# A change to a kernel

A Trainium2 kernel in Tile. Each change is traced through the code before it is run; then its result is given, and at the end why.

## The inputs

From the reference program:

~~~python
D_MODEL = 1024
BATCH = 1
SEQ = 1024
DEPTH = 2
GRID_W = 64
CTX_LEN = 256
Q_BLOCK = 128
ROPE_THETA = 10000.0
EPS = 1e-6
N_MOD = 6
MLA_HEADS = 8
MLA_NOPE = 64
MLA_ROPE = 32
MLA_V = 64
MLA_Q_RANK = 384
MLA_KV_RANK = 256
POOL_WINDOWS = (2, 4, 8, 16)
POOL_WIDTH = 512
POOL_GROUP = POOL_WIDTH // len(POOL_WINDOWS)
MIX0_IN = MLA_Q_RANK + MLA_KV_RANK + MLA_ROPE + POOL_WIDTH
MIX0_OUT = MLA_HEADS * MLA_V + POOL_WIDTH
GQA_HEADS = 8
GQA_KV_HEADS = 2
GQA_HEAD_DIM = 128
GQA_GROUP = GQA_HEADS // GQA_KV_HEADS
GQA_Q_W = GQA_HEADS * GQA_HEAD_DIM
GQA_KV_W = GQA_KV_HEADS * GQA_HEAD_DIM
D_FF = 2816
CONV_W = 3
N_EVEN = (DEPTH + 1) // 2
N_ODD = DEPTH // 2
kernel_name = 'hybrid_mla_pool_gqa_convffn_dit'
_drawn_inputs = setup_inputs
def setup_inputs(seed: int = 0) -> dict:
    key = jax.random.key(seed)
    ks = iter(jax.random.split(key, 32))
    D = D_MODEL
    def normal(shape, scale=1.0):
        return jax.random.normal(next(ks), shape, jnp.float32) * scale
    def gain(shape):
        return 1.0 + 0.05 * normal(shape)
    return {
        'x': normal((BATCH, SEQ, D)),
        'c': normal((BATCH, D)),
        'ctx': normal((BATCH, CTX_LEN, D)),
        'c_ctx': normal((D,)),
        'w_mod': normal((DEPTH, D, N_MOD * D), D ** -0.5),
        'b_mod': normal((DEPTH, N_MOD * D), 0.02),
        'mix0_w_in': normal((N_EVEN, D, MIX0_IN), D ** -0.5),
        'mla_g_q': gain((N_EVEN, MLA_Q_RANK)),
        'mla_w_uq': normal((N_EVEN, MLA_Q_RANK, MLA_HEADS * (MLA_NOPE + MLA_ROPE)), MLA_Q_RANK ** -0.5),
        'mla_g_kv': gain((N_EVEN, MLA_KV_RANK)),
        'mla_w_uk': normal((N_EVEN, MLA_KV_RANK, MLA_HEADS * MLA_NOPE), MLA_KV_RANK ** -0.5),
        'mla_w_uv': normal((N_EVEN, MLA_KV_RANK, MLA_HEADS * MLA_V), MLA_KV_RANK ** -0.5),
        'pool_w': normal((N_EVEN, len(POOL_WINDOWS), POOL_GROUP, POOL_GROUP), POOL_GROUP ** -0.5),
        'pool_scale': gain((N_EVEN, POOL_WIDTH)),
        'mix0_w_out': normal((N_EVEN, MIX0_OUT, D), MIX0_OUT ** -0.5),
        'gqa_w_in': normal((N_ODD, D, GQA_Q_W + 2 * GQA_KV_W), D ** -0.5),
        'gqa_g_q': gain((N_ODD, GQA_HEAD_DIM)),
        'gqa_g_k': gain((N_ODD, GQA_HEAD_DIM)),
        'gqa_w_out': normal((N_ODD, GQA_Q_W, D), GQA_Q_W ** -0.5),
        'ffn_w_up': normal((DEPTH, D, 2 * D_FF), D ** -0.5),
        'ffn_conv_w': normal((DEPTH, CONV_W, D_FF), CONV_W ** -0.5),
        'ffn_conv_b': normal((DEPTH, D_FF), 0.02),
        'ffn_w_down': normal((DEPTH, D_FF, D), D_FF ** -0.5),
        'g_final': gain((D,)),
    }
def setup_inputs(seed=0):
    import zlib
    import numpy as np
    out = dict(_drawn_inputs(seed))
    spreads = {}
    factors = {'ctx': 3.414,
     'mla_g_q': 8.0,
     'mla_g_kv': 5.288,
     'gqa_g_q': 8.0,
     'gqa_g_k': 8.0,
     'ffn_conv_b': 5.111}
    for name, (base, spread) in spreads.items():
        noise = np.random.default_rng([zlib.crc32(name.encode()), seed]).standard_normal(out[name].shape)
        drawn = base * np.exp(spread * noise) if base else spread * noise
        out[name] = __import__('jax').numpy.asarray(drawn.astype(out[name].dtype))
    for name, factor in factors.items():
        out[name] = (out[name] * factor).astype(out[name].dtype)
    return out
~~~

## The kernel

This version passes the check below. Parts that the changes do not touch are left out, as marked.

~~~python
from itertools import cycle, repeat
import numpy as np
import concourse.bass as bass
import concourse.tile as tile
from concourse import mybir
F32 = mybir.dt.float32
F32R = mybir.dt.float32r
BF16 = mybir.dt.bfloat16
AF = mybir.ActivationFunctionType
ALU = mybir.AluOpType
AX = mybir.AxisListType
PSUM = bass.MemoryType.PSUM
# ... lines 13 to 27 left out
ENGINES = {mybir.EngineType.PE, mybir.EngineType.DVE, mybir.EngineType.Activation, mybir.EngineType.Pool}
CH = {0: (0, 512), 1: (512, 512), 2: (1024, 256)}
# ... lines 30 to 32 left out
def f32(ap):
    return ap.bitcast(F32)
def backbone(tc, a):
    nc = tc.nc
    V, S, P, PE, dma = nc.vector, nc.scalar, nc.gpsimd, nc.tensor, nc.sync
    live = []
    def pool(name, bufs, side, space=None):
# ... lines 40 to 44 left out
        live.append(cm)
# ... lines 46 to 49 left out
    def mm3(out, pairs, first=True, last=True):
        n = 3 * len(pairs)
        i = 0
        for (wh, wl), (xh, xl) in pairs:
            for w, x in ((wh, xh), (wh, xl), (wl, xh)):
                PE.matmul(out, w, x, start=first and i == 0, stop=last and i == n - 1)
# ... lines 56 to 70 left out
    wpool, _ = pool("w", 1, "left")
    def wload(src, n=1024, p=None, tag="w", bufs=2, halves=True):
        p = p or wpool
        raw = wpool.tile([128, 1024], F32, name="raw", tag="raw", bufs=2)
        dma.dma_start(raw[:, :n], src)
        def split(act=False, later=False, small=None):
            hi, lo = [p.tile([128, 1024], F32R, name=f"w{z}", tag=tag + z if halves else tag, bufs=bufs) for z in "hl"]
            if small is not None:
                small += small_split(hi, lo, raw, n)
                return hi, lo
            def low(eng=V):
                eng.tensor_sub(lo[:, :n], raw[:, :n], f32(hi[:, :n]))
                return hi, lo
            if act:
                S.copy(hi[:, :n], raw[:, :n])
            else:
                P.tensor_scalar(out=hi[:, :n], in0=raw[:, :n], scalar1=1.0, scalar2=0.0, op0=ALU.mult, op1=ALU.add)
            return low if later else low()
        return split
# ... lines 90 to 95 left out
    def wsplit(src, n=1024, **kw):
        return wload(src, n, **kw)()
    def wk(w, k, m0=0, m1=128):
        return tuple(x[:, k * 128 + m0 : k * 128 + m1] for x in w)
    class Tmp:
        def __init__(self, p, **bufs):
            self.p, self.bufs, self.turn = p, bufs, {}
        def also(self, p, *tags):
            self.turn = {t: [p] + [self.p] * self.bufs[t] for t in tags}
        def __call__(self, tag, n, dt=F32):
# ... lines 106 to 108 left out
            if tag in self.turn:
                p = self.turn[tag].pop(0)
                self.turn[tag].append(p)
# ... lines 112 to 114 left out
        def pair(self, n):
            return self("hi", n, F32R), self("lo", n, F32R)
    def newton(v, ss, n, width, tmp, dst):
        S.activation(v, ss, AF.Identity, scale=1.0 / width, bias=epst[:, 0:1])
        ln = tmp("y", n)
        S.activation(ln, v, AF.Ln)
        S.activation(dst, ln, AF.Exp, scale=-0.5)
# ... lines 122 to 126 left out
    def add_squares(xs, n, tmp, eng=None, acc=None):
        for j, x in enumerate(xs):
# ... lines 129 to 136 left out
    def squares(xs, n, tmp, eng=None, acc=None):
        acc = add_squares(xs, n, tmp, eng, acc)
        hi, lo = tmp.pair(n)
        S.copy(hi, acc)
        V.tensor_sub(lo, acc, f32(hi))
        return acc, hi, lo
    def total(sq, n, psb):
        _, hi, lo = sq
        bank = psb("ss")[:, :n]
        PE.matmul(bank, ones, hi, start=True, stop=False)
        PE.matmul(bank, ones, lo, start=False, stop=True)
# ... lines 148 to 156 left out
    def modulate(xs, r, n, m, first, tmp, dsts):
        for k, (x, dst) in enumerate(zip(xs, dsts)):
            for f in modulate1(k, x, r, n, m, first, tmp, dst):
                f()
    def modulate1(k, x, r, n, m, first, tmp, dst, pool=True, tag=None):
        even = k % 2 == 0 or not pool
        hi, lo = dst
# ... lines 164 to 166 left out
        def scale():
            t.append(tmp(tag or ("y" if even else "z"), n))
# ... lines 169 to 173 left out
        def high():
            if even:
                S.activation(hi, t[0], AF.Identity, bias=sh)
            else:
                S.copy(hi, t[0])
# ... lines 179 to 195 left out
    def load_silc(tile_of):
        sil = []
        for w in (0, 1):
            sil.append(tile_of(f"silc{w}"))
            dma.dma_start(sil[w], d_sil[w].partition_broadcast(128))
        return sil
    def mod_load(l, n, k, wm=None):
        if wm is None:
            wm = wpool.tile([128, D], F32, name="wm", tag="raw", bufs=2)
        dma.dma_start(wm, a["wmod"][l, n * 8 + k])
        return wm
    def mod_cols(l, n, k, whos, wm=None, spare="y"):
        i = n * 8 + k
        wm = wm or mod_load(l, n, k)
        for j, w in enumerate(whos):
# ... lines 211 to 224 left out
    def raw_of(mt, c):
        c0, n = CH[c]
        if mt > 6:
            if (mt, "row") not in raws:
                raws[mt, "row"] = row(1, name="raw")
# ... lines 230 to 247 left out
    def alloc_h(p, c, bufs):
        n = CH[c][1]
# ... lines 250 to 260 left out
    tmp = Tmp(xp, x=2, y=2, z=2, hi=2, lo=2, r=2, mrow=1)
# ... lines 262 to 264 left out
    def getw(i, **kw):
        if i < len(order) and order[i] not in win:
            win[order[i]] = wload(a["win0"][order[i]], **kw)
    def split(mt):
        if mt in win and callable(win[mt]):
            win[mt] = win[mt](mt not in (4, 5, 6))
    prows = {}
    def evac(mt, c, b):
        if mt < 4 and mt not in prows:
            prow = prows[mt] = row(0, name="prow")
            V.memset(prow[:, 0:PADL], 0.0)
            V.memset(prow[:, PADL + NLAT : PADC], 0.0)
            V.memset(prow[:, PADC + NCTX : PADW], 0.0)
        c0, n = CH[c]
        if mt < 4:
            o = PADL + c0 if c < 2 else PADC
            S.copy(prows[mt][:, o : o + n], b)
        elif mt < 9:
            S.copy(raw_of(mt, c), b)
        else:
            return rope_eo(b[0:32], b[32:64], c, lambda i, z: d_kr[z, 16 * i : 16 * i + 16, c0 : c0 + n], 32, 16)
    def mm_part(mt, c):
        b = psb()[:, : CH[c][1]]
        mm3(b, [(wk(win[mt], k), H[c][k]) for k in range(8)])
        return b
    def part(mt, c):
        evac(mt, c, mm_part(mt, c))
    def load_x(c):
        c0, n = CH[c]
        xin[c] = []
        for k in range(8):
            if k % 2 == 0:
                if c == 2:
                    t2 = xp.tile([128, 512], F32, name="xin", tag="xin", bufs=4)
                    dma.dma_start(t2, a["xc"][:, k : k + 2, :])
                elif c == 0 or k < 4:
                    t2 = row(k // 2 % 2, name="xin")
            if c == 1 and k > 3:
                xin[c].append(hp.tile([128, 512], F32, name="xin", tag="h", bufs=40))
                dma.dma_start(xin[c][k], a["xl"][k, :, c0 : c0 + n])
                continue
            t = t2[:, k % 2 * n : k % 2 * n + n]
            if c < 2:
                dma.dma_start(t, a["xl"][k, :, c0 : c0 + n])
            xin[c].append(t)
    def load_mod(n, half):
        res = []
        for k in range(8):
            res.append(hp.tile([128, 512], F32, name="wn", tag="h", bufs=40))
            dma.dma_start(res[-1], a["wmodn"][n, half, k])
        return res
    def mod_rows(ws):
        b = psb("mod")[:2]
        for k in range(8):
            PE.matmul(b, scol[:, k, :], ws[k], start=k == 0, stop=k == 7)
        t = tmp("mrow", 512)[:2]
        S.copy(t, b)
        return t
    def mod_turn(n, half, t, one):
        b = psb("turn")
        for m in range(4):
            PE.transpose(b[:, 2 * m : 2 * m + 2], t[:, m * 128 : m * 128 + 128], ident[:2, :2])
        i = n * 8 + half * 4
        b = b[:, :8].rearrange("p (m w) -> p m w", w=2)
        for w in (0, 1):
            V.scalar_tensor_tensor(out=mod[0, w][:, i : i + 4], in0=b[:, :, w], scalar=one, in1=bmod[:, 0, i : i + 4], op0=ALU.add, op1=ALU.add)
# ... lines 331 to 333 left out
    def shifted(c, ks):
        n, m = CH[c][1], mod[0, c // 2]
# ... lines 336 to 347 left out
    scol = cpool.tile([128, 8, 2], F32, name="scol")
    dma.dma_start(scol, a["ccol"])
    srow = wpool.tile([128, 1024], F32, name="srow", tag="raw", bufs=2)[:2]
    dma.dma_start(srow, a["cvec"])
    S.activation(scol, scol, AF.Silu)
# ... lines 353 to 356 left out
    dma.dma_start(ident, a["ident"])
    dma.dma_start(bmod, a["bmod"])
    g10 = load_mod(1, 0)
    dma.dma_start(d_sil, srow)
    getw(0)
    getw(1)
# ... lines 363 to 369 left out
    mod_turn(0, 0, t0, 0.0)
    mod_turn(1, 0, t1, 1.0)
    shifted(0, range(4))
    split(4)
    split(5)
    getw(2, p=xp, tag="w", bufs=1)
    load_x(2)
    load_x(1)
    for t, nm in ((cols, "cols"), (convw, "convw")):
        dma.dma_start(t, a[nm])
    def parts(mts, c, ks, banks):
        for k in ks:
            for mt in mts:
                if mt not in banks:
                    banks[mt] = psb()[:, : CH[c][1]]
                mm3(banks[mt], [(wk(win[mt], k), H[c][k])], first=k == 0, last=k == 7)
        if ks[-1] == 7:
            for mt in mts:
                evac(mt, c, banks[mt])
    t0 = mod_rows(g01)
    bk = {}
    parts((4, 5), 0, range(4), bk)
    mod_turn(0, 1, t0, 0.0)
    split(6)
# ... lines 394 to 399 left out
    parts((6,), 0, range(4), bk)
    mod_turn(1, 1, t1, 1.0)
# ... lines 402 to 405 left out
    parts((4, 5, 6), 0, range(4, 6), bk)
# ... lines 407 to 409 left out
    parts((4, 5, 6), 0, range(6, 8), bk)
# ... lines 411 to 415 left out
    parts((4, 5, 6), 2, range(8), {})
    parts((4, 5, 6), 1, range(8), {})
# ... lines 418 to 421 left out
    tmp = Tmp(tp, x=3, y=2, hi=2, lo=2, r=1)
    edge = tp.tile([128, 4, 16], F32, name="edge")
    dma.dma_start(edge, a["edge"])
    rt = tp.tile([128, 2, NLAT], F32, name="rt")
    dma.dma_start(rt, a["rt"])
# ... lines 427 to 430 left out
    ph = tp.tile([128, 512], F32R, name="ph")
    pl = tp.tile([128, 512], F32R, name="pl")
    class LowRank:
        def __init__(self, mts, width, gcol, c):
            self.mts, self.width, self.gcol, self.c, self.n = mts, width, gcol, c, CH[c][1]
            self.xs = [raw_of(mt, c) for mt in mts]
            self.sq = squares(self.xs, self.n, tmp, V)
        def sum(self):
            self.ss = total(self.sq, self.n, psb)
        def root(self):
            self.r = tmp("r", self.n)
            self.rest = newton(self.sq[0], self.ss, self.n, self.width, tmp, self.r)
        def apply(self):
            self.rest()
            parts = low_of(self.mts, self.c)
            for i, (x, (hi, lo)) in enumerate(zip(self.xs, parts)):
                V.scalar_tensor_tensor(out=x, in0=x, scalar=cols[:, self.gcol + i : self.gcol + i + 1], in1=self.r, op0=ALU.mult, op1=ALU.mult)
                S.copy(hi, x)
            for x, (hi, lo) in zip(self.xs, parts):
                V.tensor_sub(lo, x, f32(hi))
    def rope_eo(e, o, c, dst, rows, keep, eng=P):
        c0, n = CH[c]
        if c < 2:
            cs, sn = rt[:rows, 0, c0 : c0 + n], rt[:rows, 1, c0 : c0 + n]
            res = []
            for x, y, op in ((e, o, ALU.subtract), (o, e, ALU.add)):
                r, r2 = tmp("x", n)[:rows], tmp("y", n)[:rows]
                V.tensor_mul(r, x, cs)
                V.tensor_mul(r2, y, sn)
                eng.tensor_tensor(out=r, in0=r, in1=r2, op=op)
                res.append(r)
        else:
            res = [e, o]
        def rest():
            ps = [[t[:rows] for t in tmp.pair(n)] for _ in res]
            for r, (hi, _) in zip(res, ps):
                S.copy(hi, r)
            for i, (r, (hi, lo)) in enumerate(zip(res, ps)):
                V.tensor_sub(lo, r, f32(hi))
                dma.dma_start(dst(i, 0), f32(hi[:keep]))
                dma.dma_start(dst(i, 1), f32(lo[:keep]))
        return rest
    class PoolOut:
        def __init__(self, g):
            self.g, self.x, self.b = g, {}, {}
# ... lines 476 to 482 stand in the diff
            self.b[c] = psb()[:, : CH[c][1]]
            mm3(self.b[c], [(wk((ph, pl), self.g), self.x[c])])
# ... lines 485 to 491 stand in the diff
            dma.dma_start(d_po[self.g, 1, :, c0 : c0 + n], f32(lo))
    wqk = {}
    def qk(j, bank):
        res = []
        for x, (src, k0, nk) in enumerate(((Q, 0, 3), (KV, 3, 2))):
            for c in (2, 0, 1):
                def piece(x=x, src=src, k0=k0, nk=nk, c=c):
                    c0, n = CH[c]
                    b = bank()[:, :n]
                    mm3(b, [(wk(wqk[j], k0 + k), low[src[k], c]) for k in range(nk)])
                    parts = []
                    for i in (0, 1):
                        hi, lo = [t[0:64, c0 : c0 + n] for t in heads[(2 * j + i) % 3][x]]
                        parts.append((b[i * 64 : i * 64 + 64, :], hi, lo))
                    for r, hi, _ in parts:
                        S.copy(hi, r)
                    for r, hi, lo in parts:
                        V.tensor_sub(lo, r, f32(hi))
                    if x == 0 and c == 2:
                        for i in (0, 1):
                            h = 2 * j + i
                            for z, t in enumerate(heads[h % 3][x]):
                                dma.dma_start(f32(t[64:80, :]), d_qr[z, h * 16 : h * 16 + 16, :])
                                dma.dma_start(f32(t[80:96, :]), d_qr[2 + z, h * 16 : h * 16 + 16, :])
                res.append(piece)
        return res
    def window(mt):
        prow = prows[mt]
        wd = WINDOWS[mt]
        cur, step = prow, 1
        while step < wd:
            h0 = 1 if step == 1 else step // 2
            nxt = row(1, name="psum")
            if step == 1:
                P.tensor_add(nxt[:, 1:PADW], prow[:, 0 : PADW - 1], prow[:, 1:PADW])
                lo_, hi_ = 1, PADW
            else:
                P.tensor_add(nxt[:, lo_ + h0 : hi_ - h0], cur[:, lo_ : hi_ - 2 * h0], cur[:, lo_ + 2 * h0 : hi_])
                lo_, hi_ = lo_ + h0, hi_ - h0
            cur, step = nxt, step * 2
        def rest():
            for s0, n in ((PADL, NLAT), (PADC, NCTX)):
                V.tensor_mul(cur[:, s0 : s0 + 8], cur[:, s0 : s0 + 8], edge[:, mt, 0:8])
                V.tensor_mul(cur[:, s0 + n - 8 : s0 + n], cur[:, s0 + n - 8 : s0 + n], edge[:, mt, 8:16])
                V.scalar_tensor_tensor(
                    out=prow[:, s0 : s0 + n], in0=cur[:, s0 : s0 + n], scalar=1.0 / wd, in1=prow[:, s0 : s0 + n],
                    op0=ALU.mult, op1=ALU.subtract,
                )
# ... lines 540 to 555 stand in the diff
    def bg():
        if loaded:
            loaded.pop(0)()
        if jobs:
            j = jobs.pop(0)
            wm = mod_load(*j, tp.tile([128, D], F32, name="wm", tag="wm", bufs=1))
            loaded.append(lambda: mod_cols(*j, (0, 1), wm))
    in_order = tc.manual_schedule(engines=ENGINES)
    in_order.__enter__()
    getw(3)
    split(7)
    getw(4)
# ... lines 568 to 620 stand in the diff
            stream.pop(0)()
    fs = {}
    def eo(c):
        c0, n = CH[c]
        xs = [low[mt, c] for mt in Q]
        e, o = psb()[:, :n], psb()[:, :n]
        mm3(e, [(wk(weo, k), xs[k]) for k in range(3)])
        mm3(o, [(wk(weo, 3 + k), xs[k]) for k in range(3)])
# ... lines 629 to 644 stand in the diff
    bg()
    part(2, 0)
    steps()
    weo = weo(True)
    bg()
    part(2, 2)
# ... lines 651 to 714 stand in the diff
    heads = {i: [[kqp.tile([128, T], F32R, name=f"{x}{i}{z}") for z in "hl"] for x in "qk"] for i in (2, 0, 1)}
    for _, k in heads.values():
        for z in (0, 1):
# ... lines 718 to 744 stand in the diff
    in_order.__exit__(None, None, None)
    close_tp()
    close_modp()
    ap, close_ap = pool("att0", 1, "right")
    vt = [ap.tile([128, 8, 128], F32R, name=f"v{t}") for t in range(10)]
    d_al = tc.dram_tile([3, 128, T], F32, name="d_al")
    class Attn:
        def __init__(self, p, psp, half, prob):
            self.p, self.ps, self.half, self.prob = p, psp, half, prob
            self.now, self.exps, self.early, self.units, self.late, self.fill = 0, [], [], [], [], []
        def bank(self, tag="S"):
            return self.ps.tile([128, 512], F32, name=tag, tag=tag, bufs={"S": 4, "T": 3}[tag])
        def slot(self, scores=None):
            self.now += 1
            todo = scores() if scores else ()
            early, self.early = self.early, []
            for f in early:
                f()
            if self.exps and self.exps[0][0] < self.now:
                _, n, f = self.exps.pop(0)
                f()
                if n < 512 and self.exps and self.exps[0][0] < self.now and self.exps[0][1] < 512:
                    self.exps.pop(0)[2]()
            for f in todo:
                f()
            first = self.units.pop(0)[1]() if self.units and self.units[0][0]() else None
            if len(self.late) >= LATE or (first is None and self.late):
                self.late.pop(0)()
            if first:
                self.late.append(first)
            if self.fill:
                self.fill.pop(0)()
# ... lines 777 to 779 left out
        def stage(self, qat, kh, kl, q0, lat, sc, *weigh):
            plan = [[(0, 0)], [(0, 512)], [(0, 1024), (1, 1024)], [(1, 0)], [(1, 512)]] if lat else [[(0, 1024), (1, 1024)]]
            rows = [self.Row(self, i, 3 if lat else 1, *sc(i)) for i in (0, 1)]
            if not lat:
                pc = wpool.tile([128, 1024], F32, name="pc", tag="raw", bufs=2)
                for i in (0, 1):
                    rows[i].p = pc[:, i * NCTX : i * NCTX + NCTX]
            for pieces in plan:
                def scores(pieces=pieces):
                    t = self.bank()
                    todo = []
                    for n, (i, kc) in enumerate(pieces):
# ... lines 792 to 794 left out
                        PE.matmul(o, qh, kh[:, ks], start=True, stop=False)
                        PE.matmul(o, qh, kl[:, ks], start=False, stop=False)
                        PE.matmul(o, ql, kh[:, ks], start=False, stop=True)
                        todo.append(lambda r=rows[i], o=o, kc=kc: r.piece(o, kc))
# ... lines 799 to 801 left out
        class Row:
            def __init__(self, at, i, n, scale, neg):
                self.at, self.i, self.n, self.scale, self.neg = at, i, n, scale, neg
                self.parts, self.ready = [], None
# ... lines 806 to 808 left out
            def piece(self, s, kc):
                mx, n, at = self.mx, self.n, self.at
                j = len(self.parts)
                self.parts.append((s, kc))
# ... lines 813 to 821 left out
                parts = self.parts if self.i == 0 else sorted(self.parts, key=lambda x: x[0].shape[-1])
                for j, (s, kc) in enumerate(parts):
                    at.exps.append((at.now, s.shape[-1], lambda s=s, kc=kc, j=j: self.exp(s, kc, j)))
            def exp(self, s, kc, j):
# ... lines 826 to 829 left out
                if j == self.n - 1:
                    self.at.early.append(self.normalise)
# ... lines 832 to 838 left out
        def weigh(self, rows, kts, pv, done):
# ... lines 840 to 843 left out
            for u in range(0, n, 2):
                def first(u=u):
                    tb = self.bank("T")
                    for j in (0, 1):
                        for i in (0, 1):
                            c = (u + j) * 128
                            PE.transpose(tb[:, (2 * j + i) * 128 : (2 * j + i) * 128 + 128], rows[i].p[:, c : c + 128], ident)
                    hi, lo = self.half("th"), self.half("tl")
                    S.copy(hi, tb)
                    V.tensor_sub(lo, tb, f32(hi))
                    def second():
                        if u == 0:
                            out.append(self.ps.tile([128, 256], F32, name="pv", tag="pv", bufs=1))
                        for j in (0, 1):
# ... lines 858 to 860 left out
                            for x, (st, mv) in enumerate(ops):
                                PE.matmul(out[0], st, mv, start=(u + j == 0 and x == 0), stop=(u + j == n - 1 and x == len(ops) - 1))
# ... lines 863 to 865 left out
                self.units.append((ready, first))
    def vpart(t, bank):
        t0 = t % 4 * 128
        b = bank()
        mm3(b, [(tuple(x[:, t0 : t0 + 128] for x in low[KV[k], t // 4]), tuple(x[:, k * 512 : k * 512 + 512] for x in wv)) for k in range(2)])
        b4 = b.rearrange("p (h d) -> p h d", d=64)
        his = [vt[t][:, par::2, par * 64 : par * 64 + 64] for par in (0, 1)]
        for par in (0, 1):
            S.copy(his[par], b4[:, par::2, :])
# ... lines 875 to 883 left out
    def prob():
        ring.append(ring.pop(0))
        return ring[-1][:, :T]
    HB = 40
    class Ring:
        def __init__(self):
            self.pools = [(cqp, "low", 25)]
            self.turn = {"h": cycle([0] * 25 + [1] * 15), "q": repeat(0)}
            self.turn.update((n, repeat(0)) for n in ("qh", "ql", "r", "th", "tl", "vo"))
            self.turn.update((n, iter([1] * 7 + [0] * 9)) for n in ("oh", "ol"))
        def tile(self, shape, dt, name, tag, bufs):
            p, tag, n = self.pools[next(self.turn[name])]
            return p.tile(shape, dt, name=name, tag=tag, bufs=n)
# ... lines 897 to 900 left out
    at.fill += [lambda t=t: vpart(t, lambda: at.bank("T")) for t in range(NV, 10)]
    A = {}
    def operand(c, k):
        hi, lo = A[c][k]
        src = f32(lo) if k < 3 else al[:, CH[c][0] : CH[c][0] + CH[c][1]]
        if k < 3:
            dma.dma_start(src, d_al[k, :, CH[c][0] : CH[c][0] + CH[c][1]])
        return small_split(hi, lo, src, CH[c][1])
    def operands(c):
        c0, n = CH[c]
        A[c] = alloc_h(hp, c, HB)
        for k in range(4, 8):
            for z, t in enumerate(A[c][k]):
                dma.dma_start(f32(t), d_po[k - 4, z, :, c0 : c0 + n])
        return [f for k in range(3) for f in operand(c, k)]
    class Out:
        def __init__(self, l, ws, groups, ops, ks):
            self.l, self.ws, self.ops, self.ks = l, ws, ops, ks
            self.jobs = [(cs, mt) for cs in groups for mt in range(8)]
            self.w, self.b = {}, {}
        def load(self, i):
            if i < len(self.jobs):
                self.w[i] = wload(self.ws[self.jobs[i][1]])
        def split(self, i, act=False, **kw):
            if i < len(self.jobs):
                self.w[i] = self.w[i](act, **kw)
        def some(self, i, c, bank, u, n):
            if u == 0:
                self.b[i, c] = bank()[:, : CH[c][1]]
            mm3(self.b[i, c], [(wk(self.w[i], k), self.ops[c][k]) for k in self.ks[u : u + n]], first=u == 0, last=u + n == 8)
        def product(self, i):
            for c in self.jobs[i][0]:
                self.some(i, c, psb, 0, 8)
# ... lines 934 to 938 left out
    for h in range(8):
        j, i = h // 2, h % 2
        if i == 0:
            if j < 3:
                wqk[j + 1] = wload(a["wqk"][j + 1], 640)
                at.fill += [lambda: None] * 4
                wqk[j + 1] = wqk[j + 1](small=at.fill)
            else:
                out0.load(0)
                at.fill += [lambda: None] * 4
                out0.split(0, small=at.fill)
        elif j < 3:
            at.fill += qk(j + 1, lambda: at.bank("T"))
        else:
            out0.load(1)
            out0.split(1, small=at.fill)
        def pv(t, h=h):
            return (vt[t][:, h, :],)
        def done(q0, last, i=i, j=j):
            def f(out):
                d0, s0 = i * 64, 64 - i * 64
                t = ap.tile([128, 256], F32, name="vo", tag="vo", bufs=1)
                S.copy(t, out)
# ... lines 962 to 964 left out
                if last and i == 1 and j < 3:
                    dma.dma_start(d_al[j], al[:, :T])
                    if j == 2:
                        at.fill += operands(0) + operands(2)
                if i == 1 and j == 3 and q0 in (256, 1024):
                    at.fill[:0] = [lambda fs=operand(q0 // 512, 3): [f() for f in fs]]
# ... lines 971 to 979 left out
    at.fill[:0] = [lambda i=i, c=c, u=u: out0.some(i, c, at.bank, u, 2) for i in (0, 1) for c in (0, 2) for u in (0, 2, 4, 6)]
    at.flush()
    while at.fill:
        at.fill.pop(0)()
# ... lines 984 to 989 left out
    for k in range(8):
        dma.dma_start(xl[k], a["xl"][k])
        if k == 0:
            dma.dma_start(xc, a["xc"])
    out0.load(2)
    hp2, _ = pool("h", 1, "left")
    hp.pools.append((hp2, "h", 15))
    keep, close_keep = pool("keep", 1, "right")
    silc = load_silc(lambda name: keep.tile([128, D], F32, name=name, tag="wx", bufs=2))
    def xs_of(c):
        c0, n = CH[c]
# ... lines 1001 to 1004 left out
    def project(ws, groups, ops, l, first, ks):
        jobs = [(g, mt) for g in range(len(groups)) for mt in range(8)]
        got = {0: first}
        def get(i):
            if i < len(jobs) and i not in got:
                got[i] = wsplit(ws[jobs[i][1]])
        for i, (g, mt) in enumerate(jobs):
            for q, c in enumerate(groups[g]):
                n = CH[c][1]
# ... lines 1014 to 1022 left out
    tmp = Tmp(np_, x=3, y=2, z=1, hi=1, lo=1)
    H = {}
    KS = (0, 2, 1, 4, 3, 6, 5, 7)
    class Norm:
        def __init__(self, l, c, first):
            self.c, self.n, self.first, self.i, self.fresh, self.late = c, CH[c][1], first, 0, {}, []
            self.m = mod[l, 1 if c == 2 else 0]
        def add(self, eng=None, tile_of=None, lag=False):
# ... lines 1031 to 1035 left out
            else:
                sq = (tile_of or tmp)("y", self.n)
                S.activation(sq, x, AF.Square)
                self.late.append(lambda e=eng or (V if self.i > 5 else P): e.tensor_add(self.acc, self.acc, sq))
# ... lines 1040 to 1042 left out
        def flush(self):
            while self.late:
                self.late.pop()()
        def split(self):
            self.flush()
            self.sq = (self.acc,) + tmp.pair(self.n)
            S.copy(self.sq[1], self.acc)
            V.tensor_sub(self.sq[2], self.acc, f32(self.sq[1]))
        def total(self):
            self.ss = total(self.sq, self.n, psb)
        def root(self):
            self.r = tmp("r", self.n)
            self.rest = newton(self.acc, self.ss, self.n, D, tmp, self.r)
# ... lines 1056 to 1060 left out
        def quick(self):
            s = {f"{x}{k}": f for k in range(8) for x, f in zip("abc", self.mod(k, k in (1, 3)))}
            for x in "a1 a0 b0 a2 c0 b2 a4 c2 b1 b4 a6 c4 c1 a3 b6 a5 c6 b5 a7 c5 b7 b3 c7 c3".split():
                s[x]()
        def mods(self, between=(), pool=True, ks=range(8), tags=(None,)):
            between = list(between)
            a, b, c = zip(*[self.mod(k, pool, None if pool and k % 2 else tags[k // 2 % len(tags)]) for k in ks])
            if not pool:
                for k in range(len(ks) + 1):
                    if between:
                        between.pop(0)()
# ... lines 1072 to 1075 left out
            for f in plan:
                if f:
                    f()
                elif between:
                    between.pop(0)()
            for f in between:
                f()
    def normed(l, c, first):
        H[c] = alloc_h(hp, c, HB)
        n = CH[c][1]
        modulate(xs_of(c), norm(xs_of(c), n, tmp, psb), n, mod[l, 1 if c == 2 else 0], first, tmp, H[c])
    def ffn(l, chunks, mods, start, finish):
# ... lines 1088 to 1092 left out
        def load(f, s):
            if f < NF and (f, s) not in W:
                W[f, s] = wload(a["wup"][l, 2 * f + s])
        def up(f, s):
            load(f, s)
# ... lines 1098 to 1104 left out
        def ahead(c):
            early[c] = psb("g")[:, : CH[c][1]]
            mm3(early[c], [(wk(W[1, 0], k), H[c][k]) for k in range(8)])
        def load_ahead():
            W[1, 0] = wload(a["wup"][l, 2], p=dp, tag="dn")
        for f in range(NF):
# ... lines 1111 to 1115 left out
            us, ts = {}, {}
            gs = {}
            def gate(c, ks=range(8)):
                n = CH[c][1]
                if f == 1 and c in early:
                    S.copy(g[:, G0[c] : G0[c] + n], early[c])
# ... lines 1122 to 1129 left out
                S.copy(g[:, G0[c] : G0[c] + n], b)
            def upper(c):
                n = CH[c][1]
                us[c] = psb("u")[:, :n]
                mm3(us[c], [(wk(W[f, 1], k), H[c][k]) for k in range(8)])
            def conv(c):
                n, o = CH[c][1], G0[c]
# ... lines 1137 to 1142 left out
                ts[c] = t2
            def mix(c):
                c0, n = CH[c]
                if c not in ts:
                    conv(c)
                s = fp.tile([128, 512], F32, name="s", tag="t", bufs=1)[:, :n]
                V.tensor_mul(s, ts[c], us[c])
                hi, lo = (x[:, c0 : c0 + n] for x in acts[f])
                S.copy(hi, s)
                V.tensor_sub(lo, s, f32(hi))
            def product(c, d, c0=None, n=None, b=None):
                if n is None:
                    c0, n = CH[c]
                b = psb("d")[:, :n] if b is None else b
                mm3(b, [(wk(W[e, 2], d), tuple(x[:, c0 : c0 + n] for x in acts[e])) for e in (f - 1, f)])
                def update():
                    x = xc[:, d, :] if c == 2 else xl[d][:, c0 : c0 + n]
                    m = mod[l, 1 if c == 2 else 0]
                    V.scalar_tensor_tensor(out=x, in0=b, scalar=m[:, 40 + d : 41 + d], in1=x, op0=ALU.mult, op1=ALU.add)
                return update
            if f == 0:
                start(gate, upper, conv, mix, lambda: down(f), load, up, mods, lambda: dp.tile([128, D], F32, name="wm", tag="dnh", bufs=2), load_ahead, ahead)
                continue
            if f == NF - 1:
                finish(gate, upper, conv, mix, lambda: down(f), product, lambda _, n: fp.tile([128, 1284], F32, name="sq", tag="g", bufs=2)[:, :n])
                break
            if 2 in chunks:
                gate(0); up(f + 1, 0); gate(2); upper(0); upper(2); mix(2)
                down(f)
                for _ in range(4 if f % 2 == 0 else EXTRA if f == 1 else 0):
                    if mods:
                        mod_cols(*mods.pop(0))
# ... lines 1175 to 1179 left out
            for _ in range(0 if f % 2 else 4):
                if mods:
                    mod_cols(*mods.pop(0))
            if f % 2 == 1:
                for c in chunks:
                    for d in range(8):
                        product(c, d)()
# ... lines 1187 to 1191 left out
    def windows(o, ends):
        def window(i, pair=None, *fs):
            if i < 15:
                o.split(i + 1, True, later=True)
            o.load(i + 2)
            if i > 8:
                o.update(i - 1, 1)
            if pair:
                n, k = pair
                (a, b, c), (a1, b1, c1) = n.mod(k, tag="hi" if k % 4 else "lo"), n.mod(k + 1)
# ... lines 1202 to 1204 left out
            while ends:
                ends.pop(0)()
            if pair:
                a1()
                b()
                ends.extend((b1, c, c1))
# ... lines 1211 to 1213 left out
    def start0(gate, upper, conv, mix, down, load, up, mods, wm_tile, *_):
# ... lines 1215 to 1217 left out
        todo = [(0, 4, k, (0, 1)) for k in range(8)] + [mods.pop(0) for _ in range(3)]
        def mod_next():
            if wms:
                mod_cols(*wms.pop(0), "hi")
            while todo and len(wms) < 2:
                j = todo.pop(0)
                wms.append((*j, mod_load(*j[:3], wm_tile())))
# ... lines 1225 to 1228 left out
        for i in range(8):
            if i == 0:
                o.split(2, True)
                o.load(3)
                o.product(2)
            if i > 2:
                o.product(i)
                o.split(i + 1, True)
                o.load(i + 2)
            if i == 1:
                o.split(3, True)
                o.load(4)
# ... lines 1241 to 1244 left out
            for _ in range(4 if i > 2 else 0):
                if lasts:
                    lasts.pop(0)()
            for _ in range((0, 1, 2, 2, 2, 2, 0, 0)[i]):
                mod_next()
        n0.split()
# ... lines 1251 to 1255 left out
        n0.root()
        n2.split()
# ... lines 1258 to 1263 left out
        n2.root()
        ends.append(n2.rest)
# ... lines 1266 to 1272 left out
        ):
            o.product(i)
            window(i, *fs)
            if i > 12:
                load(0, i - 13)
        o.product(15)
# ... lines 1279 to 1283 left out
        n1.split()
# ... lines 1285 to 1288 left out
        n1.root()
# ... lines 1290 to 1293 left out
        load(1, 0)
# ... lines 1295 to 1299 left out
        load(1, 1)
# ... lines 1301 to 1304 left out
        for _ in range(5 - EXTRA):
            mod_cols(*mods.pop(0))
        regions[-1].__exit__(None, None, None)
    def finish0(gate, upper, conv, mix, down, product, spare):
        regions.append(tc.manual_schedule(engines=ENGINES))
# ... lines 1310 to 1314 left out
        wx["k"] = wload(a["win1"][8], p=keep, tag="wx", halves=False)
# ... lines 1316 to 1320 left out
        wx["v0"] = wload(a["wv1"][0])
# ... lines 1322 to 1324 left out
        wx["v1"] = wload(a["wv1"][1])
        upper(2)
        for d in range(8):
            product(0, d)()
# ... lines 1329 to 1334 left out
        n0.split()
# ... lines 1336 to 1338 left out
        for d in range(0, 8, 2):
            b = psb("d")
            ups2 += [product(2, d + i, b=b[:, i * 256 : i * 256 + 256]) for i in (0, 1)]
# ... lines 1342 to 1344 left out
        n0.root()
# ... lines 1346 to 1349 left out
        ups = [product(1, d) for d in range(8)]
        add = lambda: n2.add(V, lag=True)
        n0.mods([lambda f=f: (f(), add()) for f in ups], tags=("hi", "lo"))
        n2.split()
# ... lines 1354 to 1359 left out
            v = vp.tile([128, 512], F32R, name=f"v1{t}", tag={4: "hi", 5: "lo", 6: "y", 7: "z"}.get(t, f"v{t}"))
# ... lines 1361 to 1367 left out
    dma.dma_start(rc, a["rc"])
    dma.dma_start(rs, a["rs"])
    k1 = [[row(g, F32R, f"k1{g}{h}") for h in "hl"] for g in (0, 1)]
    qtiles = {}
    def q_of(h, c):
        c0, n = CH[c]
# ... lines 1374 to 1384 left out
    def rope1(b, c, gcol, dst, n):
        c0 = CH[c][0]
        t = tmp("y", n)
        V.scalar_tensor_tensor(out=t, in0=b, scalar=cols[:, gcol : gcol + 1], in1=rc[:, c0 : c0 + n], op0=ALU.mult, op1=ALU.mult)
# ... lines 1389 to 1398 left out
    def getw():
        if loads:
            i = loads.pop(0)
            win[i] = wload(a["wv1"][int(i[1])] if isinstance(i, str) else a["win1"][i])
    def split(eng=P):
        i = wnext.pop(0)
        win[i] = win[i](True, True)(eng)
        getw()
    def product(mt, c, ks=range(8), b=None):
        if b is None:
            b = psb("qk")[:, : CH[c][1]]
        mm3(b, [(wk(win[mt], k), H[c][k]) for k in ks], first=ks[0] == 0, last=ks[-1] == 7)
        return b
    class Key:
        def __init__(self, g, c, b):
            self.g, self.c, self.b, self.n = g, c, b, CH[c][1]
# ... lines 1415 to 1423 left out
        def rest(self):
            c0, n = CH[self.c]
# ... lines 1426 to 1431 left out
            S.copy(k1[self.g][0][:, c0 : c0 + n], t)
        def end(self):
            c0, n = CH[self.c]
            hi, lo = (x[:, c0 : c0 + n] for x in k1[self.g])
            V.tensor_sub(lo, self.t, f32(hi))
    ssq = {}
    class Query:
        def __init__(self, h, c, b):
            self.h, self.c, self.b = h, c, b
            sq, (hi, lo) = tmp("y", 512), tmp.pair(512)
            S.activation(sq, b, AF.Square)
            S.copy(hi, sq)
            V.tensor_sub(lo, sq, f32(hi))
            self.sq = hi, lo
        def stat(self):
# ... lines 1447 to 1450 left out
            for z, x in enumerate(self.sq):
                PE.matmul(ssq[i], st, x, start=h % 4 == 0 and z == 0, stop=h % 4 == 3 and z == 1)
# ... lines 1453 to 1459 left out
        def end(self):
            if self.h % 4 == 3:
                later.append((now + 1, lambda bank=psb: scales(self.h // 4, self.c, self.r, bank)))
    wv = wx["v0"], wx["v1"]
    def values(ts, ks, banks, bank=lambda: psb("v")):
        c = ts[0] // 4
        for k in ks:
            for t in ts:
                if t not in banks:
                    banks[t] = bank()[:, :256]
                t0 = t * 128 - CH[c][0]
                mm3(banks[t], [(tuple(x[:, t0 : t0 + 128] for x in H[c][k]), tuple(x[:, (k % 4) * 256 : (k % 4) * 256 + 256] for x in wv[k // 4]))], first=k == 0, last=k == 7)
    def keep_values(ts, banks):
        for t in ts:
            hi, lo = v1_of(t)
            S.copy(hi, banks[t])
            V.tensor_sub(lo, banks[t], f32(hi))
    def roots(g, c):
        r = f32(half("r")) if g else tmp("r", 512)
        return r, newton(tmp("x", 512), ssq.pop((g, c)), 512, 128, tmp, r)
    def scales(g, c, r, bank):
        b = bank()
        for i in range(4):
            PE.transpose(b[:, i * 128 : i * 128 + 128], r[:, i * 128 : i * 128 + 128], ident)
# ... lines 1484 to 1491 left out
    def splits():
        nonlocal due
        for _ in range(due):
            split()
        due = 0
    def step(between=lambda: None):
        nonlocal old
        mt, c, b = pending.pop(0)
# ... lines 1500 to 1510 left out
    n2.root()
    n2.rest()
    n2.mods([lambda: n1.add(P)] * 8, pool=False, tags=("hi", "lo"))
    pending.append((8, 0, product(8, 0)))
    values((8, 9), range(8), bv)
    getw()
    getw()
    split(V)
    keep_values(range(4), bv)
    n1.split()
    split()
    jobs = [(8, 2), (9, 0), (9, 2), (0, 0), (8, 1), (9, 1)] + [(0, 1)] + [(h, c) for h in range(1, 8) for c in (0, 1)]
    for now, (mt, c) in enumerate(jobs):
        u = 2 if now in AGAIN else 4
        b = product(mt, c, range(u))
        if now > START:
            step(splits)
        if now in AGAIN:
            product(mt, c, range(2, 6), b)
            step()
            u = 6
        product(mt, c, range(u, 8), b)
        pending.append((mt, c, b))
        if now == 0:
            keep_values((8, 9), bv)
            n1.total()
            n1.root()
# ... lines 1538 to 1540 left out
        while later and later[0][0] < now:
            later.pop(0)[1]()
    splits()
    wv = [win["V0"], win["V1"]]
# ... lines 1545 to 1547 left out
    for c in (0, 1):
        hi, lo = q0s[c]
        S.copy(hi, q_of(0, c))
# ... lines 1551 to 1566 left out
    def qsplit(h):
        qs[h] = [wpool.tile([128, NLAT], F32R, name=f"q{z}", tag=f"w{z}", bufs=2) for z in "hl"]
# ... lines 1569 to 1577 left out
    at.fill += [lambda t=t: vfill(t) for t in (6, 7)]
    at.fill += [lambda f=f: f(lambda: at.bank("T")) for _, f in later]
    for h in range(8):
        g = h // 4
        for q0 in (0, 256, 512, 768):
            if q0 == 512:
                if h < 7:
                    at.fill += qsplit(h + 1)
                else:
                    out1.load(0)
# ... lines 1588 to 1666 left out
    tmp = Tmp(np_, x=3, y=2, z=1, hi=2, lo=2, r=2)
    def finish1(gate, upper, conv, mix, down, product, spare):
        regions.append(tc.manual_schedule(engines=ENGINES | {mybir.EngineType.SP}))
# ... lines 1670 to 1680 left out
        class Piece:
# ... lines 1682 to 1696 left out
            def split(self):
                self.flush()
                self.hi, self.lo = tmp.pair(self.n)
                S.copy(self.hi, self.acc)
                V.tensor_sub(self.lo, self.acc, f32(self.hi))
            def root(self):
                self.r = tmp("r", self.n)
                self.rest = newton(self.acc, total((None, self.hi, self.lo), self.n, psb), self.n, D, tmp, self.r)
# ... lines 1705 to 1707 left out
            def out(self, k):
                x = self.xs[k]
                if k in self.scaled:
                    P.tensor_mul(x, x, self.r)
                else:
                    V.scalar_tensor_tensor(out=x, in0=x, scalar=cols[:, GFIN + k : GFIN + k + 1], in1=self.r, op0=ALU.mult, op1=ALU.mult)
                dma.dma_start(a["y"][k, :, self.c0 : self.c0 + self.n], x)
# ... lines 1715 to 1718 left out
        turn = [1, 3, 5, 7, 4, 6]
# ... lines 1720 to 1823 left out
~~~

## The check

Each version is built for the chip and then run in the instruction-level simulator with its race detector on. The run must end, and the outputs must be finite and agree with the reference within bounds. A version can fail by a data race, a semaphore race, a deadlock, NaN or inf, wrong values, a read of memory that it has not written, or a refusal by the build. The simulator fills memory that was never written with NaN and refuses most reads of bytes that still belong to an earlier tile. Tile gives a tile its slot at its first write; tiles of one tag take their slots in the order in which the code first writes them, while other ready work may be reordered; a deadlock over slots is found when the kernel is built.

## Change 1, to the kernel above

~~~diff
--- before.py
+++ after.py
@@ -476,7 +476,7 @@
         def parts(self, c):
             o = PADL + CH[c][0] if c < 2 else PADC
             x = prows[self.g][:, o : o + CH[c][1]]
-            hi, lo = self.x[c] = tmp.pair(CH[c][1])
+            hi, lo = self.x[c] = tmp.pair(CH[c][1]) if c < 2 else (tmp("x", CH[c][1], F32R), tmp("y", CH[c][1], F32R))
             S.copy(hi, x)
             V.tensor_sub(lo, x, f32(hi))
         def product(self, c):
@@ -485,7 +485,7 @@
         def out(self, c):
             c0, n = CH[c]
             sc = cols[:, PSC + self.g : PSC + self.g + 1]
-            hi, lo = tmp.pair(n)
+            hi, lo = tmp("x", n), tmp("y", n)
             S.activation(hi, self.b[c], AF.Identity, scale=sc)
             V.scalar_tensor_tensor(out=lo, in0=self.b[c], scalar=sc, in1=f32(hi), op0=ALU.mult, op1=ALU.subtract)
             dma.dma_start(d_po[self.g, 0, :, c0 : c0 + n], f32(hi))
@@ -540,16 +540,22 @@
         return rest
     def mod_stream(n):
         b = [psb("mod")[:2] for _ in (0, 1)]
+        ws = {}
+        def load(k):
+            if k < 8:
+                ws[k] = wpool.tile([128, 1024], F32, name="wn", tag="raw", bufs=2)
+                dma.dma_start(ws[k], a["wmodg"][n, k])
         def step(k):
-            w = wpool.tile([128, 1024], F32, name="wn", tag="raw", bufs=2)
-            dma.dma_start(w, a["wmodg"][n, k])
             for h in (0, 1):
-                PE.matmul(b[h], scol[:, k, :], w[:, h * 512 : h * 512 + 512], start=k == 0, stop=k == 7)
+                PE.matmul(b[h], scol[:, k, :], ws[k][:, h * 512 : h * 512 + 512], start=k == 0, stop=k == 7)
+            load(k + 1)
         def end():
+            ts = []
             for h in (0, 1):
-                t = tmp("y", 512)[:2]
-                S.copy(t, b[h])
-                mod_turn(2 + n, h, t, 0.0)
+                ts.append(tmp("y", 512)[:2])
+                S.copy(ts[h], b[h])
+            return lambda: [mod_turn(2 + n, h, t, 0.0) for h, t in enumerate(ts)]
+        load(0)
         return [lambda k=k: step(k) for k in range(8)] + [end]
     jobs = [(0, 3, k) for k in range(8)]
     loaded = []
@@ -568,53 +574,50 @@
     k0 = LowRank(KV, 256, GKV, 0)
     k2 = LowRank(KV, 256, GKV, 2)
     part(7, 0)
+    split(8)
+    getw(5)
+    b = mm_part(7, 2)
     k0.sum()
     k2.sum()
     k0.root()
-    split(8)
+    evac(7, 2, b)
     k1 = LowRank(KV, 256, GKV, 1)
-    b = mm_part(7, 2)
-    getw(5)
+    b = mm_part(7, 1)
     k0.apply()
-    evac(7, 2, b)
     k2.root()
-    b = mm_part(7, 1)
-    k1.sum()
     bg()
     k2.apply()
-    k1.root()
     evac(7, 1, b)
     praw = wpool.tile([128, 1024], F32, name="raw", tag="raw", bufs=2)
     dma.dma_start(praw[:, :512], a["pw"])
     part(8, 0)
+    k1.sum()
+    k1.root()
     split(9)
-    k1.apply()
     q0 = LowRank(Q, 384, GQ, 0)
     part(8, 2)
+    k1.apply()
     q2 = LowRank(Q, 384, GQ, 2)
     b = mm_part(8, 1)
     getw(6)
+    evac(8, 1, b)
+    S.copy(ph, praw[:, :512])
+    V.tensor_sub(pl, praw[:, :512], f32(ph))
+    b0 = mm_part(9, 0)
     q0.sum()
     q2.sum()
     q0.root()
-    evac(8, 1, b)
-    S.copy(ph, praw[:, :512])
-    V.tensor_sub(pl, praw[:, :512], f32(ph))
     q1 = LowRank(Q, 384, GQ, 1)
-    b0 = mm_part(9, 0)
+    split(3)
+    b2 = mm_part(9, 2)
     q0.apply()
     q2.root()
+    getw(7)
+    b1 = mm_part(9, 1)
+    q2.apply()
     q1.sum()
-    b2 = mm_part(9, 2)
-    split(3)
-    q2.apply()
     q1.root()
-    getw(7)
     f0 = evac(9, 0, b0)
-    b1 = mm_part(9, 1)
-    q1.apply()
-    f2 = evac(9, 2, b2)
-    f0()
     stream = mod_stream(0)
     def steps(n=1):
         for _ in range(n):
@@ -629,16 +632,19 @@
         fs[c] = rope_eo(e, o, c, lambda i, z: d_qr[2 * i + z, :, c0 : c0 + n], 128, 128, V)
     po = {g: PoolOut(g) for g in range(4)}
     b = mm_part(3, 0)
-    f2()
+    q1.apply()
+    f2 = evac(9, 2, b2)
+    f0()
     split(2)
-    f1 = evac(9, 1, b1)
     evac(3, 0, b)
     b = mm_part(3, 2)
     steps()
+    f2()
+    f1 = evac(9, 1, b1)
+    evac(3, 2, b)
+    b = mm_part(3, 1)
     f1()
-    evac(3, 2, b)
-    bg()
-    part(3, 1)
+    evac(3, 1, b)
     w3 = window(3)
     steps()
     weo = wload(a["weo"], 768)
@@ -651,64 +657,64 @@
     steps()
     part(2, 1)
     getw(8)
+    w3()
     w2 = window(2)
     steps()
+    eo(0)
+    split(1)
     bg()
-    eo(0)
-    w3()
-    split(1)
-    po[3].parts(0)
+    eo(2)
     fs[0]()
     steps()
-    eo(2)
+    po[3].parts(0)
+    eo(1)
     fs[2]()
-    eo(1)
-    getw(9)
     steps()
     fs[1]()
     po[3].parts(2)
+    getw(9)
     b = mm_part(1, 0)
-    po[3].product(0)
     po[3].parts(1)
-    po[3].product(2)
+    bg()
     evac(1, 0, b)
     steps()
+    b = mm_part(1, 2)
+    po[3].product(0)
+    po[3].product(2)
+    evac(1, 2, b)
+    split(0)
+    turn = stream.pop(0)()
+    b = mm_part(1, 1)
+    w2()
+    po[3].product(1)
     po[3].out(0)
-    b = mm_part(1, 2)
-    split(0)
-    po[3].product(1)
-    evac(1, 2, b)
-    bg()
     po[3].out(2)
-    w2()
-    b = mm_part(1, 1)
-    po[3].out(1)
+    wqk[0] = wload(a["wqk"][0], 640)
     evac(1, 1, b)
     w1 = window(1)
-    wqk[0] = wload(a["wqk"][0], 640)
-    po[2].parts(0)
-    po[2].parts(2)
-    steps()
+    turn()
+    for c in (0, 2, 1):
+        po[2].parts(c)
     b = mm_part(0, 0)
-    po[2].product(0)
-    po[2].parts(1)
-    po[2].product(2)
+    po[3].out(1)
     evac(0, 0, b)
     bg()
+    b = mm_part(0, 2)
+    po[2].product(0)
+    po[2].product(2)
+    evac(0, 2, b)
+    wqk[0] = wqk[0](True)
+    wv = wload(a["wuv"])
     po[2].out(0)
-    wqk[0] = wqk[0](True)
-    b = mm_part(0, 2)
+    po[2].out(2)
+    b = mm_part(0, 1)
     po[2].product(1)
-    evac(0, 2, b)
-    wv = wload(a["wuv"])
-    po[2].out(2)
     w1()
-    b = mm_part(0, 1)
     evac(0, 1, b)
     w0 = window(0)
-    po[2].out(1)
     po[1].parts(0)
     po[1].parts(2)
+    po[2].out(1)
     bg()
     close_hp()
     kqp, close_kqp = pool("kq", 1, "left")
@@ -718,27 +724,27 @@
             dma.dma_start(f32(k[z][64:96, :]), d_kr[z])
     fill = qk(0, psb)
     fill.pop(0)()
+    po[1].parts(1)
     fill.pop(0)()
     wv = wv(True)
     po[1].product(0)
-    po[1].parts(1)
     po[1].product(2)
+    fill.pop(0)()
+    w0()
+    po[1].product(1)
     po[1].out(0)
+    po[1].out(2)
     fill.pop(0)()
-    po[1].product(1)
-    po[1].out(2)
-    w0()
-    bg()
-    fill.pop(0)()
-    po[1].out(1)
     po[0].parts(0)
     po[0].parts(2)
+    po[1].out(1)
     fill.pop(0)()
+    bg()
+    po[0].parts(1)
     po[0].product(0)
-    po[0].parts(1)
     po[0].product(2)
+    fill.pop(0)()
     po[0].out(0)
-    fill.pop(0)()
     po[0].product(1)
     po[0].out(2)
     po[0].out(1)
~~~

### Trace

**Step 1. Hunks in order.**
- H1, `PoolOut.parts`: chunk 2 takes `tmp("x", ..., F32R)` and `tmp("y", ..., F32R)` in place of `hi`/`lo`.
- H2, `PoolOut.out`: staging moves from an F32R pair to F32 tiles of tags `x` and `y`.
- H3, `mod_stream`: the load of tag `raw` runs one step ahead. `end` returns a function that does the two turns, so two `y` tiles live until it is called.
- H4, LowRank, evacs, splits and getw 5 and 7 move. Tags `r`, `x`, `y`, `hi`, `lo`, `raw`, `wh`, `wl` and PSUM banks are involved.
- H5, `q1.apply`, `f2`, `f0`, `f1` move; one `bg()` goes; `part(3, 1)` is opened up.
- H6, windows, `eo`, pool parts, products, outs and `bg()` are reordered; `turn` is new.
- H7, the tail with `qk` fills: the same kind of moves, with `bg()` moved.

**Step 2. Tag `r` has one slot.** It is enough that each `root` follows the previous `apply`. The new order is k0.root, k0.apply, k2.root, k2.apply, k1.root, k1.apply, q0.root, q0.apply, q2.root, q2.apply, q1.root, q1.apply. Every root after the first has its apply in front.

**Step 3. Pairs of LowRank.** Tags `hi` and `lo` have two slots. k0 and k2 hold both; `k0.sum()` and `k2.sum()` stand before `k1 = LowRank`. k1's pair is freed by `k1.sum()` before q0 asks. q0 and q2 are summed before q1. `q1.sum()` comes before `f0()` takes two pairs. `self.xs` of q1 needs `evac(8, 1, b)`, which is printed earlier. The tile that holds the squares' sum is allocated in left-out lines.

**Step 4. Tag `raw`, two slots, in order of first write.** After `split(3)`: R2, then W0 from `load(0)`. `split(2)` frees R2. First trip: step 0 reads W0 and writes W1. Step 1 reads W1 and writes W2, then weo's raw: slots W2 and weo. Step 2 frees W2 and W3 takes it; `weo(True)` frees the other. Middle trip: step 3 gives W4, `getw(8)` gives R1; step 4 frees W4 for W5; `split(1)` frees R1. Step 6 gives W7, `getw(9)` gives R0. Last trip: step 7 frees W7 and `if k < 8` stops the load; `split(0)` frees R0. Never are three needed.

**Step 5. Tags `wh`/`wl`, two slots.** split(9) needs w7: `mm_part(7, 1)` is earlier. split(3) needs w8: `mm_part(8, 1)` is earlier. split(2) needs w9: `mm_part(9, 1)` is earlier. weo needs w3: `mm_part(3, 1)` is earlier. split(1) needs w2: `part(2, 1)`. split(0) needs weo: `eo(1)`. `wqk[0](True)` needs w1: `mm_part(1, 1)`. `wv(True)` needs w0: `mm_part(0, 1)`. All free.

**Step 6. Does the stream reach `end` at `turn`?** `steps()` calls: after `mm_part(3, 2)`, after `window(3)`, after `part(2, 0)`, after `part(2, 2)`, after `window(2)`, after `fs[0]()`, after `fs[2]()`, after `evac(1, 0, b)`. That is eight, k = 0 to 7. The ninth entry is `end`, and `turn = stream.pop(0)()` gets its lambda.

**Step 7. Do the two `y` tiles of `end` lock `out(0)`?** Tag `y` has two slots and both hold `ts`. `out(0)` writes `lo` on VectorE before the line `turn()`. VectorE stops there until the transposes have read `ts[0]`. TensorE's work up to them is `mm_part(1, 1)`, `po[3].product(1)` and the transposes; their operands are written before `out(0)`. Banks live: (1,1), three of `po[3]`, two turns, so six. TensorE does not need VectorE past that point, so the wait ends, given an order kept per engine.

**Step 8. `x`/`y` of parts(2).** eo(1)'s two `x` tiles are read by `fs[1]()`, then `po[3].parts(2)` takes one `x` and one `y`. `po[3].product(2)` frees them before `end` takes two `y`. For `po[2]`, `po[1]` and `po[0]`, parts(2) holds one `y` and `out(1)` of the group before uses the other, freed by its DMA. `po[3].parts(0)` and `parts(1)` hold both pairs only after `fs[1]()`. Windows: `w3()`, `w2()`, `w1()`, `w0()` each stand before their group's parts.

**Step 9. The staging tile of `out` is F32.** `S.activation(hi, ...)` no longer writes at F32R, so `hi` keeps the whole value and `lo` is about zero. `operands` puts these bytes in F32R tiles by `f32(t)`. The high part is then not a rounded one and the low part corrects nothing, which weakens the three products of `mm3`. The Trainium skill does not say how many bits F32R keeps; a precision loss in layer 0's mixer is possible.

**Step 10. `bg()` count.** `jobs` has eight entries, (0, 3, 0) to (0, 3, 7). One call first runs the loaded entry, then loads the next; consuming entry 7 takes nine calls. Before the change:
1. before `k2.apply()`
2. before `part(3, 1)`
3. before `part(2, 0)`
4. before `part(2, 2)`
5. after `window(2)`
6. after `evac(1, 2, b)`
7. after `evac(0, 0, b)`
8. before `close_hp()`
9. after `w0()`

Calls 2, 6 and 9 are removed. Added: one after `po[3].parts(1)` and one before `po[0].parts(1)`. The new total is 9 − 3 + 2 = 8.

**Step 11. Run it.** Call 1 loads k = 0. Call 2 computes 0 and loads 1. Call 5 computes 3 and loads 4. Call 8, the last, computes 6 and loads 7. `loaded` keeps one lambda that nobody calls: after it stand `in_order.__exit__`, `close_tp()` and `close_modp()`. So `mod_cols(0, 3, 7, (0, 1), wm)` is never issued.

**Step 12. Is that column written elsewhere?** Its index is `i = n * 8 + k` = 31 in `mod[0, 0]` and `mod[0, 1]`. `mod_turn` covers n = 0 and 1, then 2 by `mod_stream(0)`, i.e. columns 0 to 23 here. `start0` has `(0, 4, k, (0, 1))`, columns 32 to 39. `product` in `ffn` reads the gate from column 40 on. Column 31 lies in the shift group 24 to 31 of layer 0's FFN norm. The allocation of `mod` and the lines that form `sh` are left out, but no printed line presets it, and `mod_turn` overwrites rather than adds.

**Step 13. Follow it.** In `modulate1` the shift enters as `bias=sh` of an Identity activation (the odd path's add is left out). At k = 7 a column never written holds NaN, so the high part of `H[c][7]` becomes NaN, and every up projection sums over k = 0 to 7.

**Step 14. Weighing.** The slot orders hold as far as they are printed. The lost ninth `bg()` is certain on every schedule and is met at layer 0's FFN norm. It is an unwritten column inside a tile written elsewhere, so it should show as NaN on the way, with an unwritten-read report the near alternative. The F32 staging of `out` is a second, softer fault that would be seen only in final values. The forecast is NaN.

Verdict before the run: it produces NaN or inf (chance of passing: 4 in 100).

### Result

The version read memory that it had not written, or went out of bounds.

~~~text
RuntimeError: Attempt to read data for sbuf tensor mod0_65 (id: 13) accessed memory that's uninitialized
~~~

## Trying a fix

Steps 10 to 12 found it. `mod0_65` is most likely the tile behind `mod[0, 0]` or `mod[0, 1]`, and its unwritten column is 31. Eight `bg()` calls leave job (0, 3, 7) loaded. A ninth call is needed, and after `po[0].out(1)` no pool parts hold tag `y`.

~~~diff
--- before.py
+++ after.py
@@ -749,4 +749,5 @@
     po[0].out(2)
     po[0].out(1)
+    bg()
     in_order.__exit__(None, None, None)
     close_tp()
~~~

The ninth call runs `mod_cols` for k = 7 inside the manual order and before `close_modp()`, so column 31 is written for both streams. `jobs` is then empty and nothing new is loaded. Its `y` tiles wait at most for DMAs of `po[0].out`, so a deadlock is unlikely. The larger risk is the fault of step 9: the F32 staging in `out` leaves an unrounded high part, which may now show as wrong values. Chance of passing: 66 in 100.

The patched version passed the check.

The run confirms that the ninth call, now last in the manual order, writes what the refused read lacked; the patched version was not run on a chip. It cures the fault and keeps every move of the change. The same call could stand beside the `bg()` before `part(2, 0)`. The wrong values that the forecast feared from step 9 did not appear. That `y` waits only for DMAs rests on left-out lines of `mod_cols`.

## Why change 1 failed

The deciding rule comes from the code: a `bg()` finishes the job that the call before it loaded, so eight jobs take nine calls. Before the change there were exactly nine, and that count alone protected the last column. The refusal of the unwritten read comes from the message. A chip would be harmed too (not run): the code would add whatever bytes that column held as the shift.

The trace in hindsight. The predicted form was wrong: the trace expected NaN and put the unwritten read second. Steps 10 and 11 decided it and hold. Step 14 is false in "it should show as NaN on the way", since the read was refused first; step 13's NaN in `H[c][7]` was never reached.

Step 8 leaves out that `po[3].parts(0)` already holds one pair when `fs[2]()` and `fs[1]()` take two each. Lines after `rt` are left out, so the slots there cannot be counted in full. The patched version passes, which settles that doubt and step 7's wait for the check. It also keeps step 9's F32 staging, so any precision loss stays within bounds. Step 12 rested on the unseen allocation of `mod`, step 13 on the unseen lines that form `sh`.

To carry over. When a reordering moves calls that each finish one queued job and load the next, count the calls before and after against the jobs plus one, and name the column that the last job writes.
